# Filler matmuls placed in TensorE's idle gaps by the offline scheduler, to keep its clock from dropping

A Trainium2 kernel in Tile, reviewed for correctness before it was run.

## The reference

~~~python
import numpy as np
import jax
import jax.numpy as jnp
from jax import lax
D_MODEL = 1024
BATCH = 1
SEQ = 1024
DEPTH = 2
HEAD_DIM = 64
A_HEADS = D_MODEL // (4 * HEAD_DIM)
IDX_HEADS = 4
IDX_DIM = 64
DSA_TOPK = 256
B_HEADS = D_MODEL // (2 * HEAD_DIM)
B_WIDTH = B_HEADS * HEAD_DIM
DECAY_LORA = 64
AAA_LORA = 64
GATE_LORA = 128
GN_EPS = 64e-5
C_HEADS = D_MODEL // (4 * HEAD_DIM)
CMP_LEN = 32
CMP_STRIDE = 16
CMP_HID = 256
SEL_LEN = 64
SEL_TOPN = 16
WIN = 512
Q_BLOCK = 128
ROPE_THETA = 10000.0
NORM_EPS = 1e-6
NEG = -1e30
MIX_WIDTH = A_HEADS * HEAD_DIM + B_WIDTH + C_HEADS * HEAD_DIM
A_COLS = (A_HEADS * HEAD_DIM, HEAD_DIM, HEAD_DIM, IDX_HEADS * IDX_DIM, IDX_DIM, IDX_HEADS)
B_COLS = (B_WIDTH, B_WIDTH, B_WIDTH, DECAY_LORA, AAA_LORA, GATE_LORA)
C_COLS = (C_HEADS * HEAD_DIM, 6 * HEAD_DIM, 3 * C_HEADS)
IN_COLS = sum(A_COLS) + sum(B_COLS) + sum(C_COLS)
FFN_HIDDEN = ((8 * D_MODEL // 3 + 255) // 256) * 256
kernel_name = 'hymba_dsa_rwkv7_nsa_block'
def rms_norm(x, g, eps=NORM_EPS):
    xf = x.astype(jnp.float32)
    y = xf * lax.rsqrt(jnp.mean(xf * xf, axis=-1, keepdims=True) + eps)
    return (y * g.astype(jnp.float32)).astype(x.dtype)
def rope(x, pos):
    half = x.shape[-1] // 2
    inv = ROPE_THETA ** (-jnp.arange(half, dtype=jnp.float32) / half)
    ang = pos.astype(jnp.float32)[..., None] * inv
    cos, sin = jnp.cos(ang), jnp.sin(ang)
    xf = x.astype(jnp.float32)
    x1, x2 = xf[..., :half], xf[..., half:]
    return jnp.concatenate([x1 * cos - x2 * sin, x2 * cos + x1 * sin], axis=-1).astype(x.dtype)
def split_cols(z, sizes):
    return jnp.split(z, np.cumsum(sizes)[:-1].tolist(), axis=-1)
def attend(q, k, v, valid):
    s = jnp.einsum('bqhd,bqkd->bqhk', q, k, preferred_element_type=jnp.float32) * HEAD_DIM ** -0.5
    s = jnp.where(valid[:, :, None, :], s, -jnp.inf)
    p = jax.nn.softmax(s, axis=-1).astype(v.dtype)
    return jnp.einsum('bqhk,bqkd->bqhd', p, v)
def dsa_mixer(q, k, v, iq, ik, iw, q_g, k_g):
    B, T = q.shape[:2]
    pos = jnp.arange(T)
    q = rope(rms_norm(q, q_g), pos[:, None])
    k = rope(rms_norm(k, k_g), pos)
    iq = rope(iq, pos[:, None]).astype(jnp.float32)
    ik = rope(ik, pos).astype(jnp.float32)
    iw = iw.astype(jnp.float32)
    topk = min(DSA_TOPK, T // 4)
    def block(i):
        t0 = i * Q_BLOCK
        tq = t0 + jnp.arange(Q_BLOCK)
        qb = lax.dynamic_slice_in_dim(q, t0, Q_BLOCK, axis=1)
        iqb = lax.dynamic_slice_in_dim(iq, t0, Q_BLOCK, axis=1)
        iwb = lax.dynamic_slice_in_dim(iw, t0, Q_BLOCK, axis=1)
        score = jnp.einsum('bqh,bqhs->bqs', iwb,
                           jax.nn.relu(jnp.einsum('bqhd,bsd->bqhs', iqb, ik)))
        score = jnp.where(pos[None, None, :] <= tq[None, :, None], score, -jnp.inf)
        _, idx = lax.top_k(score, topk)
        ks = jax.vmap(lambda kb, ib: kb[ib])(k, idx)
        vs = jax.vmap(lambda vb, ib: vb[ib])(v, idx)
        return attend(qb, ks, vs, idx <= tq[None, :, None])
    o = lax.map(block, jnp.arange(T // Q_BLOCK))
    return jnp.moveaxis(o, 0, 1).reshape(B, T, A_HEADS * HEAD_DIM)
def rwkv7_mixer(zb, mu, w0, w2, a0, a2, g2, k_k, k_a, r_k, ln_w, ln_b):
    B, T, _ = zb.shape
    f32 = jnp.float32
    z_prev = jnp.pad(zb, ((0, 0), (1, 0), (0, 0)))[:, :-1]
    z = zb + (z_prev - zb) * mu
    r, k, v, wd, ad, gd = split_cols(z, B_COLS)
    w_log = -jax.nn.softplus(-(w0 + jnp.tanh(wd) @ w2).astype(f32)) - 0.5
    decay = jnp.exp(-jnp.exp(w_log))
    a = jax.nn.sigmoid((a0 + ad @ a2).astype(f32))
    g = jax.nn.sigmoid(gd) @ g2
    hs = lambda t: t.reshape(B, T, B_HEADS, HEAD_DIM)
    kk = hs((k * k_k).astype(f32))
    kk = kk / jnp.maximum(jnp.linalg.norm(kk, axis=-1, keepdims=True), 1e-12)
    k = hs(k.astype(f32) * (1.0 + (a - 1.0) * k_a))
    r, v, a, decay = hs(r.astype(f32)), hs(v.astype(f32)), hs(a), hs(decay)
    def step(S, inp):
        r_t, w_t, k_t, v_t, kk_t, a_t = inp
        sa = jnp.einsum('bhij,bhj->bhi', S, kk_t)
        S = (S * w_t[:, :, None, :] - sa[..., None] * (kk_t * a_t)[:, :, None, :]
             + v_t[..., None] * k_t[:, :, None, :])
        return S, jnp.einsum('bhij,bhj->bhi', S, r_t)
    xs = tuple(jnp.moveaxis(t, 1, 0) for t in (r, decay, k, v, kk, a))
    S0 = jnp.zeros((B, B_HEADS, HEAD_DIM, HEAD_DIM), f32)
    _, y = lax.scan(step, S0, xs)
    y = jnp.moveaxis(y, 0, 1)
    mean = jnp.mean(y, axis=-1, keepdims=True)
    var = jnp.mean((y - mean) ** 2, axis=-1, keepdims=True)
    y = ((y - mean) * lax.rsqrt(var + GN_EPS)).reshape(B, T, B_WIDTH) * ln_w + ln_b
    bonus = jnp.sum(r * k * r_k, axis=-1, keepdims=True) * v
    y = (y + bonus.reshape(B, T, B_WIDTH)) * g
    return y.astype(zb.dtype)
def nsa_mixer(q, kc, vc, ks, vs, kw, vw, gates, q_g, k_g, pe, w1, w2):
    B, T = q.shape[:2]
    f32 = jnp.float32
    pos = jnp.arange(T)
    scale = HEAD_DIM ** -0.5
    q = rope(rms_norm(q, q_g), pos[:, None])
    n_cmp = (T - CMP_LEN) // CMP_STRIDE + 1
    starts = np.arange(n_cmp) * CMP_STRIDE
    end_pos = starts + CMP_LEN - 1
    blk_idx = starts[:, None] + np.arange(CMP_LEN)[None, :]
    def compress(x, j):
        blk = x[:, blk_idx] + pe[j]
        h = jax.nn.gelu(blk.reshape(B, n_cmp, CMP_LEN * HEAD_DIM) @ w1[j])
        return h @ w2[j]
    k_cmp = rope(rms_norm(compress(kc, 0), k_g), jnp.asarray(end_pos))
    v_cmp = compress(vc, 1)
    s = jnp.einsum('bthd,bnd->bhtn', q, k_cmp, preferred_element_type=f32) * scale
    cmp_valid = jnp.asarray(end_pos)[None, :] <= pos[:, None]
    p = jax.nn.softmax(jnp.where(cmp_valid, s, NEG), axis=-1) * cmp_valid
    o_cmp = jnp.einsum('bhtn,bnd->bthd', p.astype(vc.dtype), v_cmp)
    n_blk = T // SEL_LEN
    sel_start = np.arange(n_blk) * SEL_LEN
    overlap = ((starts[:, None] <= sel_start[None, :] + SEL_LEN - 1)
               & (end_pos[:, None] >= sel_start[None, :])).astype(np.float32)
    imp = jnp.einsum('bhtn,nj->btj', p, jnp.asarray(overlap))
    blk = jnp.arange(n_blk)
    cur = pos // SEL_LEN
    admissible = blk[None, :] * SEL_LEN <= pos[:, None]
    forced = (blk[None, :] == 0) | (blk[None, :] == cur[:, None]) | (blk[None, :] == cur[:, None] - 1)
    imp = jnp.where(admissible, jnp.where(forced, jnp.inf, imp), -jnp.inf)
    top_n = min(SEL_TOPN, n_blk)
    _, sel = lax.top_k(imp, top_n)
    ks = rope(rms_norm(ks, k_g), pos)
    kw = rope(rms_norm(kw, k_g), pos)
    ks_blk = ks.reshape(B, n_blk, SEL_LEN, HEAD_DIM)
    vs_blk = vs.reshape(B, n_blk, SEL_LEN, HEAD_DIM)
    kw_pad = jnp.pad(kw, ((0, 0), (WIN, 0), (0, 0)))
    vw_pad = jnp.pad(vw, ((0, 0), (WIN, 0), (0, 0)))
    in_blk = jnp.arange(SEL_LEN)
    def block(i):
        t0 = i * Q_BLOCK
        tq = t0 + jnp.arange(Q_BLOCK)
        qb = lax.dynamic_slice_in_dim(q, t0, Q_BLOCK, axis=1)
        selb = lax.dynamic_slice_in_dim(sel, t0, Q_BLOCK, axis=1)
        kg = jax.vmap(lambda kb, ib: kb[ib])(ks_blk, selb).reshape(B, Q_BLOCK, top_n * SEL_LEN, HEAD_DIM)
        vg = jax.vmap(lambda vb, ib: vb[ib])(vs_blk, selb).reshape(B, Q_BLOCK, top_n * SEL_LEN, HEAD_DIM)
        kpos = (selb[..., None] * SEL_LEN + in_blk).reshape(B, Q_BLOCK, top_n * SEL_LEN)
        o_slc = attend(qb, kg, vg, kpos <= tq[None, :, None])
        kwb = lax.dynamic_slice_in_dim(kw_pad, t0, WIN + Q_BLOCK, axis=1)
        vwb = lax.dynamic_slice_in_dim(vw_pad, t0, WIN + Q_BLOCK, axis=1)
        wpos = t0 - WIN + jnp.arange(WIN + Q_BLOCK)
        wvalid = ((wpos[None, :] <= tq[:, None]) & (wpos[None, :] > tq[:, None] - WIN)
                  & (wpos[None, :] >= 0))
        sw = jnp.einsum('bqhd,bkd->bqhk', qb, kwb, preferred_element_type=f32) * scale
        sw = jnp.where(wvalid[None, :, None, :], sw, -jnp.inf)
        o_win = jnp.einsum('bqhk,bkd->bqhd', jax.nn.softmax(sw, axis=-1).astype(vwb.dtype), vwb)
        return o_slc, o_win
    o_slc, o_win = lax.map(block, jnp.arange(T // Q_BLOCK))
    unblock = lambda o: jnp.moveaxis(o, 0, 1).reshape(B, T, C_HEADS, HEAD_DIM)
    g = jax.nn.sigmoid(gates.astype(f32)).reshape(B, T, C_HEADS, 3)
    o = g[..., 0:1] * o_cmp + g[..., 1:2] * unblock(o_slc) + g[..., 2:3] * unblock(o_win)
    return o.reshape(B, T, C_HEADS * HEAD_DIM).astype(q.dtype)
def setup_inputs(seed: int = 0) -> dict:
    key = jax.random.key(seed)
    ks = iter(jax.random.split(key, 32))
    nrm = lambda shape, s: jax.random.normal(next(ks), shape, jnp.float32) * s
    L, D = DEPTH, D_MODEL
    return {
        'x': nrm((BATCH, SEQ, D), 1.0),
        'c': nrm((BATCH, D), 1.0),
        'ada_w': nrm((L, D, 6 * D), 0.5 * D ** -0.5),
        'ada_b': nrm((L, 6 * D), 0.01),
        'norm1_g': 1.0 + nrm((L, D), 0.02),
        'w_in': nrm((L, D, IN_COLS), D ** -0.5),
        'dsa_q_g': 1.0 + nrm((L, HEAD_DIM), 0.02),
        'dsa_k_g': 1.0 + nrm((L, HEAD_DIM), 0.02),
        'rwkv_mu': jax.random.uniform(next(ks), (L, sum(B_COLS)), jnp.float32),
        'rwkv_w0': nrm((L, B_WIDTH), 0.5),
        'rwkv_w2': nrm((L, DECAY_LORA, B_WIDTH), DECAY_LORA ** -0.5),
        'rwkv_a0': nrm((L, B_WIDTH), 0.1),
        'rwkv_a2': nrm((L, AAA_LORA, B_WIDTH), AAA_LORA ** -0.5),
        'rwkv_g2': nrm((L, GATE_LORA, B_WIDTH), GATE_LORA ** -0.5),
        'rwkv_k_k': 0.85 + nrm((L, B_WIDTH), 0.05),
        'rwkv_k_a': 1.0 + nrm((L, B_WIDTH), 0.05),
        'rwkv_r_k': nrm((L, B_HEADS, HEAD_DIM), 0.1),
        'rwkv_ln_w': 1.0 + nrm((L, B_WIDTH), 0.02),
        'rwkv_ln_b': nrm((L, B_WIDTH), 0.01),
        'nsa_q_g': 1.0 + nrm((L, HEAD_DIM), 0.02),
        'nsa_k_g': 1.0 + nrm((L, HEAD_DIM), 0.02),
        'nsa_pe': nrm((L, 2, CMP_LEN, HEAD_DIM), 0.02),
        'nsa_w1': nrm((L, 2, CMP_LEN * HEAD_DIM, CMP_HID), (CMP_LEN * HEAD_DIM) ** -0.5),
        'nsa_w2': nrm((L, 2, CMP_HID, HEAD_DIM), CMP_HID ** -0.5),
        'w_out': nrm((L, MIX_WIDTH, D), MIX_WIDTH ** -0.5),
        'norm2_g': 1.0 + nrm((L, D), 0.02),
        'ffn_wi': nrm((L, D, 2 * FFN_HIDDEN), D ** -0.5),
        'ffn_wo': nrm((L, FFN_HIDDEN, D), FFN_HIDDEN ** -0.5),
    }
def reference(x, c, ada_w, ada_b, norm1_g, w_in, dsa_q_g, dsa_k_g, rwkv_mu, rwkv_w0, rwkv_w2,
              rwkv_a0, rwkv_a2, rwkv_g2, rwkv_k_k, rwkv_k_a, rwkv_r_k, rwkv_ln_w, rwkv_ln_b,
              nsa_q_g, nsa_k_g, nsa_pe, nsa_w1, nsa_w2, w_out, norm2_g, ffn_wi, ffn_wo):
    B, T, _ = x.shape
    for l in range(DEPTH):
        mod = jax.nn.silu(c) @ ada_w[l] + ada_b[l]
        sh1, sc1, g1, sh2, sc2, g2 = jnp.split(mod[:, None, :], 6, axis=-1)
        h = rms_norm(x, norm1_g[l]) * (1.0 + sc1) + sh1
        z = h @ w_in[l]
        za, zb, zc = split_cols(z, (sum(A_COLS), sum(B_COLS), sum(C_COLS)))
        qa, ka, va, iq, ik, iw = split_cols(za, A_COLS)
        o_a = dsa_mixer(qa.reshape(B, T, A_HEADS, HEAD_DIM), ka, va,
                        iq.reshape(B, T, IDX_HEADS, IDX_DIM), ik, iw, dsa_q_g[l], dsa_k_g[l])
        o_b = rwkv7_mixer(zb, rwkv_mu[l], rwkv_w0[l], rwkv_w2[l], rwkv_a0[l], rwkv_a2[l], rwkv_g2[l],
                          rwkv_k_k[l], rwkv_k_a[l], rwkv_r_k[l], rwkv_ln_w[l], rwkv_ln_b[l])
        qc, kvc, gc = split_cols(zc, C_COLS)
        kc, vc, ksl, vsl, kwn, vwn = jnp.split(kvc, 6, axis=-1)
        o_c = nsa_mixer(qc.reshape(B, T, C_HEADS, HEAD_DIM), kc, vc, ksl, vsl, kwn, vwn, gc,
                        nsa_q_g[l], nsa_k_g[l], nsa_pe[l], nsa_w1[l], nsa_w2[l])
        mixed = jnp.concatenate([o_a, o_b, o_c], axis=-1) @ w_out[l]
        x = x + g1 * mixed
        h = rms_norm(x, norm2_g[l]) * (1.0 + sc2) + sh2
        gate, up = jnp.split(h @ ffn_wi[l], 2, axis=-1)
        x = x + g2 * ((jax.nn.silu(gate) * up) @ ffn_wo[l])
    return x
_first_inputs = setup_inputs
def setup_inputs(seed=0):
    import zlib
    import numpy as np
    out = dict(_first_inputs(seed))
    spreads = {}
    factors = {'ada_b': 3.811,
     'norm1_g': 7.633,
     'dsa_q_g': 64.0,
     'dsa_k_g': 64.0,
     'rwkv_a0': 6.86,
     'rwkv_k_k': 64.0,
     'rwkv_k_a': 5.074,
     'rwkv_ln_w': 64.0,
     'rwkv_ln_b': 64.0,
     'nsa_q_g': 64.0,
     'nsa_k_g': 64.0,
     'nsa_pe': 64.0,
     'norm2_g': 44.897,
     'rwkv_w0': 8.0,
     'rwkv_w2': 8.0,
     'nsa_w1': 4.254,
     'nsa_w2': 3.453}
    for name, (base, spread) in spreads.items():
        noise = np.random.default_rng([zlib.crc32(name.encode()), seed]).standard_normal(out[name].shape)
        drawn = base * np.exp(spread * noise) if base else spread * noise
        out[name] = jnp.asarray(drawn.astype(out[name].dtype))
    for name, factor in factors.items():
        out[name] = (out[name] * factor).astype(out[name].dtype)
    return out
_narrow_inputs = setup_inputs
def setup_inputs(seed=0):
    out = dict(_narrow_inputs(seed))
    wider = {'dsa_q_g': 8.71, 'dsa_k_g': 8.54, 'rwkv_k_k': 12.0, 'rwkv_ln_w': 12.0, 'rwkv_ln_b': 12.0}
    for name, times in wider.items():
        mean = out[name].mean()
        out[name] = (mean + times * (out[name] - mean)).astype(out[name].dtype)
    return out
_drawn_inputs = setup_inputs
def setup_inputs(seed=0):
    import zlib
    import numpy as np
    out = dict(_drawn_inputs(seed))
    spreads = {}
    factors = {}
    for name, (base, spread) in spreads.items():
        noise = np.random.default_rng([zlib.crc32(name.encode()), seed]).standard_normal(out[name].shape)
        drawn = base * np.exp(spread * noise) if base else spread * noise
        out[name] = jnp.asarray(drawn.astype(out[name].dtype))
    for name, factor in factors.items():
        out[name] = (out[name] * factor).astype(out[name].dtype)
    return out
~~~

## The kernel before

This version passed the check below.

Parts that the change does not touch are left out, as marked.

~~~python
import bisect
import heapq
import math
from contextlib import ExitStack
import numpy as np
import concourse.bacc as bacc
import concourse.bass as bass
import concourse.tile as tile
from concourse import mybir
from concourse._compat import with_exitstack
F32 = mybir.dt.float32
F32R = mybir.dt.float32r
BF16 = mybir.dt.bfloat16
I32 = mybir.dt.int32
I8 = mybir.dt.int8
AF = mybir.ActivationFunctionType
ALU = mybir.AluOpType
AX = mybir.AxisListType
PSUM = bass.MemoryType.PSUM
DRAM = bass.MemoryType.DRAM
L = 2
T = 1024
D = 1024
HF = 512
NB = 8
KT = 8
FH = 2816
NHT = FH // 128
TOPK = 256
NEG = -1e30
BIG = 3e38
EXPH = math.exp(-0.5)
NCMP = 63
A0, B0, C0 = 0, 708, 2500
A_Q, A_K, A_V, A_IQ, A_IK, A_IW = 0, 256, 320, 384, 640, 704
B_R, B_K, B_V, B_WD, B_AD, B_GD = (B0 + o for o in (0, 512, 1024, 1536, 1600, 1664))
C_Q, C_KC, C_VC, C_KS, C_VS, C_KW, C_VW, C_G = (C0 + o for o in (0, 256, 320, 384, 448, 512, 576, 640))
def _cols(*pairs):
    return [c for s, n in pairs for c in range(s, s + n)]
FT = [
# ... lines 41 to 49 left out
FTI = {n: i for i, (n, _) in enumerate(FT)}
TMC = _cols((A_V, 64), (C_VS, 64), (C_VW, 64), (A_IW, 4), (C_G, 12))
TMW = 208
VEC = {}
# ... lines 54 to 59 left out
NV = _o
MU = {"gd": 12, "i2": 13, "i3": 14}
for _p in range(4):
    MU[f"r{_p}"], MU[f"k{_p}"], MU[f"v{_p}"] = _p, 4 + _p, 8 + _p
CN = {}
# ... lines 65 to 70 left out
NCN = _o
def consts():
# ... lines 73 to 92 left out
    n = np.tile(np.arange(64)[None, :], (8, 1))
# ... lines 94 to 107 left out
def lay_out(inp):
    f = lambda n: np.asarray(inp[n])
    A = {}
# ... lines 111 to 178 left out
class Weave:
# ... lines 180 to 251 left out
    def lifetimes(self):
# ... lines 253 to 258 left out
        for scope, ev in self.events.items():
            peak = {}
            at = ev[-1][0]
            for step, tag, n in reversed(ev):
                while at > step:
                    p.peak[scope, at] = dict(peak)
                    at -= 1
                peak[tag] = max(0, peak.get(tag, 0) + n)
            for at in range(at, -1, -1):
                p.peak[scope, at] = dict(peak)
            for step, tag, n in ev:
                s = p.need.setdefault((scope, step), {}).setdefault(tag, [0, 0])
# ... lines 271 to 273 left out
        for h in self.tiles:
            scope, step = h.first
            if h.scope != scope:
                for at in range(step + 1):
                    k = p.keep.setdefault((scope, at), {})
                    k[h.tag] = k.get(h.tag, 0) + 1
        return p
    def fits(self, s):
        need = self.plan.need.get((s.scope, s.step), {})
        free = {tag: n - self.used.get(tag, 0) for tag, n in self.bufs.items()}
        if all(n[1] <= 0 for n in need.values()):
            return True
        if any(free[tag] < n[1] for tag, n in need.items()):
            return False
        rest = [(self.plan.peak.get((o.scope, o.step), {}), self.due.get(o.scope, {}),
                 self.plan.keep.get((o.scope, o.step), {})) for o in self.live if o.step and o is not s]
        due = dict(self.due.get(s.scope, {}))
        for tag, n in need.items():
            free[tag] -= n[0]
            due[tag] = due.get(tag, 0) + n[0]
        rest.append((self.plan.peak.get((s.scope, s.step + 1), {}), due, self.plan.keep.get((s.scope, s.step + 1), {})))
        rest.sort(key=lambda r: sum(r[2].values()))
        while rest:
            for r in rest:
                if all(n <= free[tag] for tag, n in r[0].items()):
                    for tag, n in r[1].items():
                        free[tag] += n
                    for tag, n in r[2].items():
                        free[tag] -= n
                    rest.remove(r)
                    break
            else:
                return False
        return True
    def when(self, w):
        if w is None:
            return self.now()
        if isinstance(w, (int, float)):
            return self.now() + w
        if not isinstance(w, (tuple, list)):
            w = (w,)
        return max(self.ready.get(a.tensor.name, 0.0) for a in w)
    def add(self, prio, gen, scope=None):
        c = self.cur
        c.children += 1
        self.live.append(Stream(prio, self.now(), len(self.live) + 1e-3, gen, scope or (c.scope, "child", c.children)))
    def enter(self, *scope):
        self.cur.enter(scope)
    def run(self, *streams):
        for p, g in streams:
            self.add(p, g)
        n = idle = 0
        while self.live:
            now = self.now()
            ready = sorted((s for s in self.live if s.time <= now + 1e-9), key=lambda s: (s.prio, s.turn))
            s = next((s for s in ready if not self.plan or self.fits(s)), None)
            if idle > 1000 and ready:
                s = ready[0]
            if s is None:
                later = [s.time for s in self.live if s.time > now + 1e-9]
                if later:
                    self.free["PE"] = min(later)
                    continue
                idle = 2000
                continue
            self.cur = s
            try:
                w = next(s.gen)
            except StopIteration:
                self.live.remove(s)
                continue
            n += 1
            s.time, s.turn = self.when(w), n
            idle += 1
            if not isinstance(w, (int, float)):
                s.step += 1
                idle = 0
class Plan:
    pass
LAT = {"PE": 0.21, "V": 0.05, "S": 0.06, "G": 0.06, "D": 0.0}
OVER = {"V": 0.078, "S": 0.05, "G": 0.04}
def cost_of(key, name, aps, kw):
    n = max(x.free_size() if callable(x.free_size) else x.free_size for x in aps[:2])
    psum = any(x.space == PSUM for x in aps)
    acc = "accum_out" in kw
    if key == "V":
        more = 0.055 if len(aps) - acc - (name in ("scalar_tensor_tensor", "tensor_tensor", "tensor_tensor_scan",
                                                   "copy_predicated", "tensor_tensor_reduce")) > 2 else 0.0
        if name in ("tensor_reduce", "reduce_max", "reciprocal", "transpose", "tensor_tensor_reduce"):
            return 0.15 + n / 960.0 + (0.085 if acc else 0.0), False
        if acc or psum:
            return 0.15 + more + n / 960.0 + (0.085 if acc else 0.0), False
        if name == "memset":
# ... lines 367 to 369 left out
        if name == "tensor_tensor_scan":
            return 0.17 + n / 487.0, True
        far = any(x.ap[-1][0] > 2 for x in aps)
        return 0.15 + more + n / (600.0 if far else 960.0), True
    if key == "S":
        return (0.16 if psum else 0.2) + n / 1200.0 + 0.09 * (len(aps) - 2), False
    if key == "G":
        if name == "tensor_tensor":
            return 0.18 + n / (461.0 if all(x.ap[-1][0] for x in aps[1:]) else 570.0), True
        return 0.11 + n / 1220.0, name != "memset"
    a, b = aps[:2]
    plain = all(len(x.ap) <= 2 and x.ap[0][1] == 128 for x in (a, b))
    return 0.375 if plain else 0.63, False
class Timed:
    def __init__(self, eng, key, weave, program):
        self.eng, self.key, self.weave, self.program = eng, key, weave, program
    def __getattr__(self, name):
        f = getattr(self.eng, name)
        def call(*a, **k):
            a, k = [flat(x) for x in a], {n: flat(x) for n, x in k.items()}
            aps = [x for x in a + list(k.values()) if isinstance(x, bass.AP)]
            outs = [aps[0]] + ([k["accum_out"]] if "accum_out" in k else [])
            c, port = cost_of(self.key, name, aps, k)
            n = max(x.free_size() if callable(x.free_size) else x.free_size for x in aps[:2])
            self.weave.issue(self.key, 2.0 + n / 390.0 if self.key == "D" else c, aps, outs)
            if self.program is not None:
                self.program.add(self.key, name, a, k, aps, outs, c, port=port)
            else:
                f(*a, **k)
        return call
class Born:
    def __init__(self, pool, shape, dt, name, tag, place):
        self.pool, self.shape, self.dt, self.name, self.tag, self.place = pool, shape, dt, name, tag, place
        self.recs, self.before, self.constant = [], None, False
class Rec:
    __slots__ = ("key", "name", "a", "k", "cost", "deps", "n", "users", "pe", "func", "port", "prio", "scope")
def spread(offset, dims, unit):
    m = (1 << unit) - 1
    for step, count in dims:
        have = 1
        while step and have < count:
            more = min(have, count - have)
            m |= m << (more * step * unit)
            have += more
    return m << (offset * unit)
def first_row(ap):
    row = 1
    for x in ap.tensor.shape[1:]:
        row *= x
    return ap.offset // row
class Program:
    def __init__(self):
        self.recs, self.born, self.places, self.masks = [], {}, {}, {}
        self.touched = {}
    def bear(self, ap, pool, shape, dt, name, tag, place):
        b = self.born[ap.tensor.name] = Born(pool, shape, dt, name, tag, place)
        b.before = self.places.get(place)
        self.places[place] = b
    def region(self, ap, born):
        key = (ap.offset, ap.ap, str(ap.dtype), born.pool == "dram", tuple(ap.tensor.shape))
        got = self.masks.get(key)
        if got is None:
            if born.pool == "dram":
                got = (1, spread(ap.offset, ap.ap, 1))
            else:
                row = 1
                for x in ap.tensor.shape[1:]:
                    row *= x
                unit = {BF16: 2, I8: 1}.get(ap.dtype, 4)
                p, c = divmod(ap.offset, row)
                step, count = ap.ap[0]
                parts = spread(p, [(step // row, count)], 1)
                got = (parts, spread(c, ap.ap[1:], unit))
            self.masks[key] = got
        return got
    def add(self, key, name, a, k, aps, outs, cost, pe=None, port=False):
        r = Rec()
        r.key, r.name, r.a, r.k, r.cost, r.pe, r.port = key, name, a, k, cost, pe, port
        r.n, r.deps, r.users = len(self.recs), set(), []
        r.prio, r.scope = self.weave.cur.prio, self.weave.cur.scope
        r.func = a[2] if key == "S" and name == "activation" else None
        wrote = {id(x) for x in outs}
        for ap in aps:
            born = self.born.get(ap.tensor.name)
            if born is None:
                continue
            writes = id(ap) in wrote or (ap is aps[0])
            own = self.touched.setdefault(ap.tensor.name, ([], []))
            if born.pool == "ps":
                hit = False
                for e, w, eng in own[0]:
                    if w or writes:
                        r.deps.add(e)
                        hit = True
                if writes:
                    own[0].clear()
                if not hit and born.before is not None:
                    r.deps.update(born.before.recs)
                own[0].append((r.n, writes, key))
            else:
                p, m = self.region(ap, born)
                hit = False
                for side in ((0, 1) if writes else (0,)):
                    keep = []
                    for e in own[side]:
                        if e[1] & p and e[2] & m and e[0] != r.n:
                            r.deps.add(e[0])
                            hit = True
                            if writes and not e[1] & ~p and not e[2] & ~m:
                                continue
                        keep.append(e)
                    own[side][:] = keep
                if not hit and born.before is not None:
                    r.deps.update(born.before.recs)
                if writes:
                    assert not born.constant
                    own[0].append((r.n, p, m))
                elif born.pool != "const" or len(born.recs) < 400:
                    own[1].append((r.n, p, m))
                else:
                    born.constant = True
            born.recs.append(r.n)
        r.deps.discard(r.n)
        self.recs.append(r)
    def order(self):
        recs, chip, LATER = self.recs, Chip(), 100
        size, seen, place = {}, {}, []
        for r in recs:
            size[r.scope] = size.get(r.scope, 0) + 1
        for r in recs:
            k = seen[r.scope] = seen.get(r.scope, -1) + 1
            by = SHIFTS.get(r.scope, (0,))
            place.append((r.n + by[k * len(by) // size[r.scope]], r.n))
        rank = [n for _, n in sorted(place)]
        pos = [0] * len(recs)
        for k, n in enumerate(rank):
            pos[n] = k
        kinds, begun = {}, set()
        missing = [len(r.deps) for r in recs]
        for r in recs:
            for d in r.deps:
                recs[d].users.append(r.n)
        ready = {e: [] for e in ENGINES}
        coming = {e: [] for e in ENGINES}
        at = [0.0] * len(recs)
        for r in recs:
            if not missing[r.n]:
                heapq.heappush(coming[r.key], (0.0, pos[r.n]))
        out = []
        while len(out) < len(recs):
            best = None
            for e in ENGINES:
                t = chip.free[e]
                if not ready[e]:
                    if not coming[e]:
                        continue
                    t = max(t, coming[e][0][0])
                while coming[e] and coming[e][0][0] <= t:
                    q = heapq.heappop(coming[e])[1]
                    heapq.heappush(ready[e], q)
                    if e == "PE":
                        heapq.heappush(kinds.setdefault(Chip.shape_of(recs[rank[q]]), []), q)
                q = ready[e][0]
                if e == "PE" and Chip.shape_of(recs[rank[q]]) != chip.shape:
                    same = kinds.get(chip.shape)
                    while same and same[0] in begun:
                        heapq.heappop(same)
                    if same and same[0] - q <= LATER:
                        q = same[0]
                r = recs[rank[q]]
                s = max(chip.start(r), at[r.n])
                if s > t + 0.1 and r.port:
                    for m in heapq.nsmallest(8, ready[e])[1:]:
                        r = recs[rank[m]]
                        if not r.port and t + r.cost < s + 0.1:
                            q, s = m, max(t, at[r.n])
                            break
                if best is None or s < best[0]:
                    best = (s, e, q)
            s, e, q = best
            if ready[e][0] == q:
                heapq.heappop(ready[e])
            else:
                ready[e].remove(q)
                heapq.heapify(ready[e])
            if e == "PE":
                begun.add(q)
            n = rank[q]
            end = chip.put(recs[n], s)
            out.append((s, n))
            for u in recs[n].users:
                v = recs[u]
                at[u] = max(at[u], chip.after(recs[n], v, s, end))
                missing[u] -= 1
                if not missing[u]:
                    heapq.heappush(coming[v.key], (at[u], pos[u]))
        self.span = max(chip.free.values())
        self.starts = {n: s for s, n in out}
        out.sort()
        return [recs[n] for _, n in out]
    def issue(self, tc, order, pools, inputs):
        nc = tc.nc
        engines = {"PE": nc.tensor, "V": nc.vector, "S": nc.scalar, "G": nc.gpsimd, "D": nc.sync}
        made = {}
        def real(x):
            if not isinstance(x, bass.AP):
                return x
            name = x.tensor.name
            t = made.get(name)
            if t is None:
                b = self.born.get(name)
                if b is None:
                    t = inputs[name]
                elif b.tag is None:
                    t = pools[b.pool].tile(b.shape, b.dt, name=b.name)
                else:
                    t = pools[b.pool].tile(b.shape, b.dt, name=b.name, tag=b.tag, bufs=1)
                made[name] = t
            h = t.tensor if t.dtype == x.dtype else t.bitcast(x.dtype).tensor
            return bass.AP(tensor=h, offset=x.offset, ap=x.ap)
        with tc.manual_schedule():
            for r in order:
                getattr(engines[r.key], r.name)(*[real(x) for x in r.a], **{n: real(x) for n, x in r.k.items()})
SHIFTS = {
    (('F', 0, 0), 'child', 2): (-298,), (('F', 0, 1), 'child', 1): (-20,), (('F', 0, 1), 'child', 2): (-55,),
    (('F', 1, 0), 'child', 1): (-226,), (('F', 1, 1), 'child', 1): (14,), (('first', 'child', 1), 'child', 1): (51,),
    'first': (-798,), (('D', 0, 0), 'child', 3): (35,), (('D', 0, 0), 'child', 6): (24,),
    (('D', 0, 0), 'child', 7): (-109,), (('D', 0, 0), 'child', 8): (-15,), (('D', 0, 0), 'child', 9): (10,),
    (('D', 0, 1), 'child', 3): (-6,), (('D', 0, 1), 'child', 5): (-63,), (('D', 0, 1), 'child', 6): (150,),
    (('D', 0, 1), 'child', 7): (-257,), (('D', 0, 1), 'child', 8): (-565,), (('D', 0, 1), 'child', 9): (26,),
    (('D', 1, 0), 'child', 3): (2,), (('D', 1, 0), 'child', 5): (4,), (('D', 1, 0), 'child', 6): (28,),
    (('D', 1, 0), 'child', 7): (-40,), (('D', 1, 0), 'child', 8): (-83,), (('D', 1, 0), 'child', 9): (2,),
    (('D', 1, 1), 'child', 3): (97,), (('D', 1, 1), 'child', 5): (5,), (('D', 1, 1), 'child', 6): (-129,),
    (('D', 1, 1), 'child', 7): (-50,), (('D', 1, 1), 'child', 9): (-16,),
    ((('D', 0, 0), 'child', 1), 'child', 1): (-351,), ((('D', 0, 1), 'child', 1), 'child', 1): (22,),
    ((('D', 1, 0), 'child', 1), 'child', 1): (48,), ((('D', 1, 1), 'child', 1), 'child', 1): (-11,),
    (('D', 0, 0), 'child', 1): (9,), (('D', 1, 0), 'child', 1): (33,), ('att', 0, 'A', 0): (1,),
    ('att', 0, 'A', 1): (-237,), ('att', 0, 'A', 2): (-1,), ('att', 0, 'A', 4): (21,), ('att', 0, 'A', 6): (-41,),
    ('att', 0, 'A', 7): (6,), ('att', 0, 'C', 0): (-27,), ('att', 0, 'C', 2): (15,), ('att', 0, 'C', 4): (4,),
    ('att', 0, 'C', 6): (15,), ('att', 0, 'C', 7): (84,), ('att', 1, 'A', 0): (4,), ('att', 1, 'A', 1): (128,),
    ('att', 1, 'A', 2): (438,), ('att', 1, 'A', 3): (105,), ('att', 1, 'A', 4): (-348,), ('att', 1, 'A', 5): (150,),
    ('att', 1, 'A', 6): (163,), ('att', 1, 'A', 7): (-249,), ('att', 1, 'C', 1): (-76,), ('att', 1, 'C', 2): (-8,),
    ('att', 1, 'C', 3): (-3,), ('att', 1, 'C', 4): (-54,), ('att', 1, 'C', 6): (-384,), ('att', 1, 'C', 7): (23,),
    (('D', 0, 0), 'child', 10): (33,), (('D', 0, 0), 'child', 2): (-32,), (('D', 0, 1), 'child', 10): (-24,),
    (('D', 0, 1), 'child', 2): (222,), (('D', 0, 1), 'child', 4): (8,), (('D', 1, 0), 'child', 10): (30,),
    (('D', 1, 0), 'child', 4): (-2,), (('D', 1, 1), 'child', 10): (8,), (('D', 1, 1), 'child', 2): (2,),
    (('D', 1, 1), 'child', 4): (4,), (('rw', 0, 0, 0), 'child', 1): (-24,), (('rw', 0, 0, 1), 'child', 1): (-30,),
    (('rw', 0, 1, 0), 'child', 1): (23,), (('rw', 0, 1, 1), 'child', 1): (-175,),
    (('rw', 0, 2, 1), 'child', 1): (14,), (('rw', 0, 3, 0), 'child', 1): (37,),
    (('rw', 0, 3, 1), 'child', 1): (-175,), (('rw', 1, 0, 0), 'child', 1): (93,),
    (('rw', 1, 0, 1), 'child', 1): (1066,), (('rw', 1, 1, 0), 'child', 1): (-83,),
    (('rw', 1, 1, 1), 'child', 1): (355,), (('rw', 1, 2, 0), 'child', 1): (5,),
    (('rw', 1, 2, 1), 'child', 1): (-236,), (('rw', 1, 3, 0), 'child', 1): (10,),
    (('rw', 1, 3, 1), 'child', 1): (260,), ('rw', 0, 0, 0): (3,), ('rw', 0, 2, 1): (-2,), ('rw', 0, 3, 1): (-7,),
    ('rw', 1, 0, 1): (-12,), ('rw', 1, 1, 0): (-55,), ('rw', 1, 2, 1): (5,), ('rw', 1, 3, 0): (-49,),
    ('rw', 1, 1, 1): (-42,), ('rw', 1, 2, 0): (-1,), ('rw', 1, 3, 1): (-72,), ('first', 'child', 2): (22,),
    ('first', 'child', 5): (11,), ('first', 'child', 9): (151,), (('F', 1, 0), 'child', 2): (-347,),
    (('F', 1, 1), 'child', 2): (-652,), ('F', 0, 0): (-99,), ('F', 0, 1): (2,), ('F', 1, 0): (6,),
    ('F', 1, 1): (109,), ('first', 'child', 3): (-2,), (('F', 1, 0), 'child', 3): (16,),
    (('F', 1, 1), 'child', 3): (550,),
}
ENGINES = ("PE", "V", "S", "G", "D")
class Chip:
    STRETCH, LOW, HIGH = 3.413, 0.55, 0.85
    def __init__(self):
        self.free = {e: 0.0 for e in ENGINES}
        self.cells = [[0.0] * 4 for _ in range(4)]
        self.shape = 4, 4
        self.port, self.wire, self.table, self.ring = 0.0, 0.0, None, [0.0] * 8
        self.stretch, self.work, self.over, self.slow, self.lost = 0, 0.0, 0.0, False, 0.0
    @staticmethod
    def shape_of(r):
        rows, cols, _ = r.pe
        return rows[1] - rows[0], cols[1] - cols[0]
    def start(self, r):
        t = self.free[r.key]
        if r.key == "PE":
            rows, cols, _ = r.pe
            shape = self.shape_of(r)
            part, changed = shape != (4, 4), shape != self.shape
# ... lines 650 to 655 left out
    def put(self, r, s):
        if r.key == "PE":
            rows, cols, c = r.pe
            while s >= (self.stretch + 1) * self.STRETCH:
                share, self.work = (self.work + min(self.over, self.STRETCH)) / self.STRETCH, 0.0
                self.over = max(0.0, self.over - self.STRETCH)
                self.slow = share < (self.HIGH if self.slow else self.LOW)
                self.stretch += 1
            shape = self.shape_of(r)
            part, changed = shape != (4, 4), shape != self.shape
            more = 0.105 if changed and not part else 0.0
            step = c if not part or r.a[1].dtype != F32 else c / 2
            if part and changed:
                step += 0.05
            if part and cols[1] - cols[0] == 1:
                step = 0.014
            share = 1.0 if not part else (rows[1] - rows[0]) * (cols[1] - cols[0]) / 16.0
            if self.slow:
                self.lost += c * (share if share > 0.3 else 0.3)
                c, step = c * 2, step * 2
            self.work += c if not part else c * max(0.3, share)
            if not part or step < 0.05:
                for i in range(*rows):
                    self.cells[i][cols[0]:cols[1]] = [s + c + more] * (cols[1] - cols[0])
            self.shape = shape
            self.free["PE"] = s + step + more
            return s + c
        if r.key == "D":
            self.free["D"] = s + r.cost
            size = r.a[0].free_size() * r.a[0].partition_size() * 4
            self.wire = max(self.wire, s + r.cost) + size / 390e3
# ... lines 687 to 691 left out
        if r.port:
            self.port = s + c
        self.free[r.key] = s + c - OVER[r.key]
        return s + c
    def after(self, r, u, s, end):
        if r.key == u.key:
            return s if r.key == "PE" else end + 0.035 if r.key != "D" else end
        return end + LAT[r.key]
def open_pools(ctx, tc):
    return dict(const=ctx.enter_context(tc.tile_pool(name="const", bufs=1)),
                s=ctx.enter_context(tc.tile_pool(name="s", bufs=1)),
                sm=ctx.enter_context(tc.tile_pool(name="sm", bufs=1)),
                ps=ctx.enter_context(tc.tile_pool(name="ps", bufs=8, space=PSUM)),
                dram=ctx.enter_context(tc.tile_pool(name="dram", bufs=1, space=DRAM)))
@with_exitstack
def trace(ctx: ExitStack, tc: tile.TileContext, A, out, layers=L, plan=None, program=None):
# ... lines 708 to 710 left out
    def new(pool, shape, dt, name, tag=None, bufs=1):
# ... lines 712 to 714 left out
        if tag is None:
            t = pools[pool].tile(list(shape), dt, name=name)
        else:
            t = pools[pool].tile(list(shape), dt, name=name, tag=tag, bufs=1)
        if program is not None:
            program.bear(t, pool, list(shape), dt, name, tag, (pool, tag or name))
        return t
    SB = dict(s=50, d=34, w=8)
    SG = {n: "w" for n in ("wraw", "wlo", "whi")} if "w" in SB else {}
# ... lines 724 to 726 left out
    AHEAD, RAWA = 2, 2
    PT = {'mm':'mm','tm':'mm','ss':'mm','rb':'mm','xt':'mm','out':'mm'}
    PB = dict(ps=6,mm=2)
    wv = Weave({**SB, **PB}, plan)
    if program is not None:
        program.weave = wv
    V, S, G, SY = (Timed(e, k, wv, program) for e, k in ((nc.vector, "V"), (nc.scalar, "S"), (nc.gpsimd, "G"), (nc.sync, "D")))
    PE = nc.tensor
# ... lines 735 to 738 left out
    def slot(name, dt=F32):
        tag = SG.get(name, "s")
        name = nm(name)
        return wv.tile(tag, lambda tag: new("s", [128, 1024 if dt == BF16 else HF], dt, name, tag))
    def pst(name="ps"):
        tag = PT.get(name, "ps")
        name = nm(name)
        return wv.tile(tag, lambda tag: new("ps", [128, HF], F32, name, tag))
# ... lines 747 to 749 left out
    K = {}
# ... lines 751 to 954 left out
    LH = [(l, h) for l in range(layers) for h in range(2)]
# ... lines 956 to 1001 left out
    LEAD = {("D", 1, 1): 2, ("F", 1, 1): 2}
    class Lead:
# ... lines 1004 to 1025 left out
        def dense(self, consume):
            t = slot("lead")
            yield from dense(self.act, KT, lambda ps: S.copy(t, ps))
            self.left.append((t, consume))
        def end(self, get):
            if not self.n:
                return (yield from get())[0]
# ... lines 1033 to 1088 left out
    LY = []
# ... lines 1090 to 1172 left out
    SPL = 1
# ... lines 1174 to 1582 left out
    def attend(l, b, kind, q12, vcol, blocks, bias, s0, gate, po, st, final):
# ... lines 1584 to 1592 left out
        P = []
# ... lines 1594 to 1662 left out
    def nsa(l, b, q12):
# ... lines 1664 to 1667 left out
        P = slot("pc")
# ... lines 1669 to 1753 left out
    NBUF = 3
# ... lines 1755 to 1792 left out
    def rw_unit(l, p, hf):
# ... lines 1794 to 1884 left out
        LT = lambda hh, j, i: Am[hh][i][halves[i], j * 128:j * 128 + 64]
# ... lines 1886 to 1889 left out
        W = slot("W")
# ... lines 1891 to 1982 left out
        for j in range(4):
            for hh in range(2):
                for i in range(2):
                    mm(py[halves[i], ct_(hh, j)], Am[hh][i][:, j * 128 + 64:j * 128 + 128], UV[i][:, ct_(hh, j)],
                       start=j == 0 and hh == 0, stop=False, skip_group_check=True)
        yield sd
        for c in range(8):
            j, par = divmod(c, 2)
            mm(py[halves[par], j * 128:(j + 1) * 128], pT[:, c * 64:(c + 1) * 64],
               v4(sd[c // 4])[:, c % 4], start=False, stop=True, skip_group_check=True)
        S.copy(yy, py)
        y8 = yy.rearrange("p (g n) -> p g n", g=8)
# ... lines 1995 to 2015 left out
    def rw_worker(tasks, mine=lambda t: True):
        while tasks:
            if not mine(tasks[0]):
                yield 2.0
                continue
            l, p, h = tasks.pop(0)
            wv.enter("rw", l, p, h)
# ... lines 2023 to 2028 left out
    NG = 4
# ... lines 2030 to 2034 left out
    def items_F(l, h):
# ... lines 2036 to 2038 left out
        for grp in groups:
# ... lines 2040 to 2044 left out
            for fo in range(KT):
                yield A["wo"][l, fo][:, grp[0]:grp[0] + len(grp), :], len(grp) * 128
    def ffn(l, h):
        yield from until(*[("att", k, l, b) for k in "CA" for b in range(4 * h, 4 * h + 4)],
# ... lines 2049 to 2054 left out
        for i, fo in out_order(l, h):
            if len(act) < (4 if i == 0 else KT):
                act += [load_o(k) for k in range(len(act), 4 if i == 0 else KT)]
                if i is None:
                    yield act[3]
            if i != 0 and not lead:
                yield from until(("mod", l, 2))
                lead = Lead(("F", l, h), gains(l, "n2", 32), mod[l][:, 24:32])
            if len(xt) <= fo:
                xt.append(slot("x"))
                SY.dma_start(xt[fo], xsp[l, h][fo])
# ... lines 2066 to 2072 left out
        get = urgent(norm(xt, sqs, lead.a, lead.b))
        act, left = None, lead.n
        for grp in groups:
            av = []
            last = grp is groups[-1] and l + 1 < layers
            for j in grp:
# ... lines 2079 to 2084 left out
                for consume in (c_g, c_u):
                    if left:
                        left -= 1
                        yield from lead.dense(consume)
                        continue
                    if not act:
                        act = yield from lead.end(get)
                    yield from dense(act, KT, consume)
            if last:
                yield from until(("mod", l + 1, 0))
                sqs, lead = Squares(), Lead(("D", l + 1, h), gains(l + 1, "n1", 8), mod[l + 1][:, 0:8])
            for fo in range(KT):
                def c_x(ps, fo=fo, last=last):
                    V.scalar_tensor_tensor(xt[fo], ps, mod[l][:, 40 + fo:41 + fo], xt[fo], op0=ALU.mult, op1=ALU.add)
                    if last:
                        lead.add(xt[fo])
                        sqs.add(xt[fo])
                yield from dense(av, len(av), c_x)
                if grp is groups[-1] and l + 1 == layers and fo == KT // 2 - 1:
                    wv.add(PR["main"] - 0.5, store(h, xt, 0))
# ... lines 2105 to 2110 left out
            t0 = (4 * h + j) * 128
            yield xt[4 * kh + 3]
            ps = pst("out")
            for q in range(4):
                transpose(ps[:, q * 128:(q + 1) * 128], xt[4 * kh + q][:, j * 128:(j + 1) * 128])
            r = slot("ot")
            if j % 2:
                V.tensor_copy(r, ps)
            else:
                S.copy(r, ps)
            SY.dma_start(out[t0:t0 + 128, kh * 512:(kh + 1) * 512], r)
    seq = [("D", 0, 0), ("D", 0, 1)]
    for l in range(layers):
        for h in range(2):
            seq.append(("F", l, h))
            if l + 1 < layers:
                seq.append(("D", l + 1, h))
    feed = Feed([i for k, l, h in seq for i in (items_D(l, h) if k == "D" else items_F(l, h))])
    PR = dict(**{} or dict(index=1, topk=0, cmp=2, att=2, rw=3, rw2=4, lora=2, mod=7, main=8))
    GATE = 0
    NA = 1
    X = {}
    blocks = new("const", [128, 128], F32R, "blocks")
    def consts_():
        yield from until(("mod", 0, 0))
        for x in halves:
            S.activation(blocks[:, x], K["blkw"][:, x.start // 4:x.start // 4 + 1].to_broadcast([128, 64]), AF.Copy)
        for dt, *names in ((BF16, "mask"), (BF16, "msi", "cmpv"), (BF16, "cmpb"), (BF16, "rst"), (I8, "lev", "levT")):
            conv(dt, *names)
            yield
        z = slot("zero")
        G.memset(z, 0.0)
        for t in invs:
            for n, at in ((128, 0), (2, 128 * HF)):
                SY.dma_start(bass.AP(tensor=t.tensor, offset=t.offset + at, ap=[[HF, n], [1, HF]]), z[:n])
    def start(h):
        if h:
            yield from until(("k3",0,0))
        xt, sqs = yield from load_x(h)
        yield from until(("mod", 0, 0))
        act = yield from urgent(norm(xt, sqs, gains(0, "n1", 8), mod[0][:, 0:8]))()
        def get():
            yield from ()
            return act
        X[0, h] = spills(0, h, xt), get
        flags.add(("pre", h))
    def main():
        for kind, l, h in seq:
            wv.enter(kind, l, h)
            yield 0.0
            if kind == "D":
                if l == 0:
                    yield from until(("pre", h))
                yield from proj(l, h, *X.pop((l, h)))
            else:
                X[l + 1, h] = yield from ffn(l, h)
    def mods():
        yield from until(("v0",0,0))
        for l in range(layers):
            for rnd in range(3):
                if l == 1 and rnd == 0:
                    yield from until(("rw",0,0,1))
                if l or rnd:
                    yield from mod_round(l, rnd, 4 if l == 0 else 2)
    aq = [t for l in range(layers) for h in range(2) for t in
# ... lines 2176 to 2181 left out
def block_kernel(tc, A, out, layers=L):
    class Found(Exception):
        pass
    plan, program = None, None
    for program in (None, Program()):
        nc = bacc.Bacc("TRN2", target_bir_lowering=False, num_devices=1)
        B = {n: nc.dram_tensor(n, a.shape, F32, kind="ExternalInput").ap() for n, a in A.items()}
        o = nc.dram_tensor("o", out.shape, F32, kind="ExternalOutput").ap()
        try:
            with tile.TileContext(nc) as first:
                plan = trace(first, B, o, layers, plan, program)
                raise Found
        except Found:
            pass
    inputs = {B[n].tensor.name: a for n, a in A.items()}
    inputs[o.tensor.name] = out
    with ExitStack() as ctx:
        program.issue(tc, program.order(), open_pools(ctx, tc), inputs)
_NAMES = ["x", "cT", "ada", "vec", "win", "wtm", "w1", "w2", "rwa", "rg2", "wout", "wi", "wo", "const", "cos", "sin"]
def kernel(**inputs):
# ... lines 2202 to 2208 left out
    for n in _NAMES:
        arrays[f"in_{n}_dram"] = arr[n]
        A[n] = nc.dram_tensor(f"in_{n}_dram", arr[n].shape, _mybir.dt.from_np(arr[n].dtype), kind="ExternalInput").ap()
    out = nc.dram_tensor("out_0_dram", (T, D), F32, kind="ExternalOutput").ap()
# ... lines 2213 to 2217 left out
~~~

## The change

The scheduler in `Program.order` now looks for gaps of at least 0.8 µs ahead of a TensorE instruction and fills them with throwaway bf16 matmuls, so that the activity monitor keeps the array at full clock. Each filler multiplies two constants already in SBUF (`msi` and part of `mask`). It writes either the bank of a PSUM tile that is about to be started, or the unused upper 256 columns of a live attention output bank. `issue` emits the fillers in time order among the real instructions, and nothing reads their results.

~~~diff
--- before.py
+++ after.py
@@ -419,9 +419,9 @@
     return ap.offset // row
 class Program:
     def __init__(self):
         self.recs, self.born, self.places, self.masks = [], {}, {}, {}
-        self.touched = {}
+        self.touched, self.warm = {}, ()
     def bear(self, ap, pool, shape, dt, name, tag, place):
         b = self.born[ap.tensor.name] = Born(pool, shape, dt, name, tag, place)
         b.before = self.places.get(place)
         self.places[place] = b
@@ -514,10 +514,11 @@
         at = [0.0] * len(recs)
         for r in recs:
             if not missing[r.n]:
                 heapq.heappush(coming[r.key], (0.0, pos[r.n]))
-        out = []
-        while len(out) < len(recs):
+        out, ends, left = [], {}, len(recs)
+        self.fills, self.outputs = 0, [b for b in self.born.values() if b.name.startswith("po_")]
+        while left:
             best = None
             for e in ENGINES:
                 t = chip.free[e]
                 if not ready[e]:
@@ -551,23 +552,56 @@
                 heapq.heappop(ready[e])
             else:
                 ready[e].remove(q)
                 heapq.heapify(ready[e])
+            n = rank[q]
             if e == "PE":
                 begun.add(q)
-            n = rank[q]
-            end = chip.put(recs[n], s)
+                s = max(s, self.fill(chip, out, ends, s, [rank[m] for m in [q] + ready[e] + [m for _, m in coming[e]]]))
+            left -= 1
+            end = ends[n] = chip.put(recs[n], s)
             out.append((s, n))
             for u in recs[n].users:
                 v = recs[u]
                 at[u] = max(at[u], chip.after(recs[n], v, s, end))
                 missing[u] -= 1
                 if not missing[u]:
                     heapq.heappush(coming[v.key], (at[u], pos[u]))
         self.span = max(chip.free.values())
-        self.starts = {n: s for s, n in out}
-        out.sort()
-        return [recs[n] for _, n in out]
+        self.starts = {n: s for s, n in out if isinstance(n, int)}
+        out.sort(key=lambda x: x[0])
+        return [recs[n] if isinstance(n, int) else n for _, n in out]
+    WAIT, REST = 0.8, 0.35
+    def fill(self, chip, out, ends, s, coming):
+        t = chip.free["PE"]
+        if s - t < self.WAIT or not all(x in ends for a in self.warm for x in self.born[a.tensor.name].recs[:2]):
+            return s
+        r, x = self.recs[coming[0]], None
+        for n in coming:
+            first = self.recs[n]
+            b = self.born[first.a[0].tensor.name]
+            old = b.before.recs if b.before is not None else []
+            if b.recs[0] == n and all(m in ends and ends[m] + 0.3 < t for m in old):
+                x, n = first.a[0], 512
+                break
+        else:
+            for b in self.outputs:
+                if b.recs[0] in ends and any(m not in ends for m in b.recs):
+                    x, n = self.recs[b.recs[0]].a[0], 256
+        if x is None:
+            return s
+        c = n / 2400.0 + 0.0136
+        bank = bass.AP(tensor=x.tensor, offset=512 - n, ap=[[512, 128], [1, n]])
+        f = Rec()
+        f.key, f.a, f.pe = "PE", (bank, self.warm[0], self.warm[1][:, :n]), ((0, 4), (0, 4), c)
+        while True:
+            at = chip.start(f)
+            if at + c * (2 if chip.slow else 1) + self.REST > s:
+                break
+            chip.put(f, at)
+            out.append((at, f.a))
+            self.fills += 1
+        return max(s, chip.start(r))
     def issue(self, tc, order, pools, inputs):
         nc = tc.nc
         engines = {"PE": nc.tensor, "V": nc.vector, "S": nc.scalar, "G": nc.gpsimd, "D": nc.sync}
         made = {}
@@ -588,8 +622,11 @@
             h = t.tensor if t.dtype == x.dtype else t.bitcast(x.dtype).tensor
             return bass.AP(tensor=h, offset=x.offset, ap=x.ap)
         with tc.manual_schedule():
             for r in order:
+                if isinstance(r, tuple):
+                    nc.tensor.matmul(*[real(x) for x in r], start=True, stop=True, skip_group_check=True)
+                    continue
                 getattr(engines[r.key], r.name)(*[real(x) for x in r.a], **{n: real(x) for n, x in r.k.items()})
 SHIFTS = {
     (('F', 0, 0), 'child', 2): (-298,), (('F', 0, 1), 'child', 1): (-20,), (('F', 0, 1), 'child', 2): (-55,),
     (('F', 1, 0), 'child', 1): (-226,), (('F', 1, 1), 'child', 1): (14,), (('first', 'child', 1), 'child', 1): (51,),
@@ -2137,8 +2174,10 @@
             S.activation(blocks[:, x], K["blkw"][:, x.start // 4:x.start // 4 + 1].to_broadcast([128, 64]), AF.Copy)
         for dt, *names in ((BF16, "mask"), (BF16, "msi", "cmpv"), (BF16, "cmpb"), (BF16, "rst"), (I8, "lev", "levT")):
             conv(dt, *names)
             yield
+        if program is not None:
+            program.warm = K["msi"], K["mask"][:, 128:640]
         z = slot("zero")
         G.memset(z, 0.0)
         for t in invs:
             for n, at in ((128, 0), (2, 128 * HF)):
~~~

## The check

The check is the build for the chip, then a run in the instruction-level simulator with its race detector on. The run must end, and the outputs must be finite and agree with the reference within bounds. The ways it can end:

A. it passes
B. a data race: two accesses to the same memory (SBUF, PSUM or DRAM) that nothing orders, a PSUM bank conflict among them
C. a semaphore race: a wait that different increments can meet, or an increment or clear that is not ordered with a wait and can change what the wait sees
D. deadlock or hang: instructions wait on each other for ever, whether the build finds the cycle, the simulator stops, or the run times out
E. NaN or inf turns up in an output or on the way
F. wrong values: finite, but they differ from the reference by more than the check allows
G. a read of memory that was never written or still holds another tile's data, or an access out of bounds
H. the build refuses the kernel: no space, an operand or instruction that the hardware rules do not allow, or a check of the builder such as low-precision accumulation
I. the chip stops the program with an error

## The review, before the run

**Filler into a live `po_` bank (least trust).** When no waiting TensorE record opens a fresh tile, the `else` branch takes an output tile. Its condition is `b.recs[0] in ends and any(m not in ends for m in b.recs)`, so the first record is scheduled and others are still to come. The filler's AP starts at `offset=512 - n` with n = 256, which is columns 256 to 511 on all 128 partitions. Four heads of 64 features by 128 queries need 256 columns on 128 partitions, so the data probably does not overlap.

The accumulate state does overlap. Every filler is issued with `start=True, stop=True, skip_group_check=True`. The Trainium skill's PSUM page says that a first matmul clears the written-bits of the whole 2 KiB bank on each quadrant it writes, not only of its own columns. The filler therefore clears the bits for columns 0 to 255 in all four quadrants. The next `start=False` matmul of `po` then overwrites the partial sum instead of adding to it.

The kernel already depends on this rule. `py` is started with `start=j == 0 and hh == 0`, and its other columns rely on bits which that one start cleared. The simulator follows the bits, and the earlier version passed.

`attend(..., po, st, final)` receives its accumulator from outside, with what look like a started state and a last flag. This suggests that key blocks, and for NSA several branches, add into one bank over a long time. Gaps of 0.8 µs are likely there, while scores, exponentials and transposes are prepared. Losing earlier key blocks gives finite wrong rows. `skip_group_check=True` silences the group check. The body of `attend` is not shown. If every PV group ran as an unbroken burst, fillers would fall only between groups and do no harm.

**Filler into a fresh bank.** `b.recs[0] == n` and `ends[m] + 0.3 < t` for every record of `b.before` put the old tile's accesses earlier in time, and so earlier in emission. The real first write follows on TensorE and must already cope with stale bits. This is safe if its output is an fp32 view. A bf16 view would break the `[512, 128]` partition step. The visible transposes into `ps` are written straight to fp32 tiles.

**Bank conflicts.** The filler goes through `real(x)` to the same Tile tensor, so Tile orders it against VectorE and ScalarE readers of that bank, disjoint columns included. It can delay a reader but should not race.

**Warm operands.** The test asks only that the first two records of each constant are in `ends`, not that they ended before `t`. A filler dated at `t` could in principle be sorted ahead of a conversion dated inside the gap. The second record of `msi` is probably its first use in RWKV, long after the conversion, with TensorE work between. That makes this unlikely. The operands appear to be 128 by 128 and 128 by 512 in bf16, which is legal.

**Order and counts.** `left` replaces `len(out)`, so fillers do not end the loop early. `out.sort(key=lambda x: x[0])` is stable and insertion order is topological, so ties are safe. `starts` drops the tuple entries. The filler loop ends because each `chip.put` advances TensorE's free time. No semaphore is written by hand, and a filler waits only on earlier instructions, so no cycle appears.

**Slots.** A filler that creates a tile does so after the old tile's last access. A `po` filler comes before that tile's last record. Neither changes the order of tiles within a tag.

**Numerics.** If `mask` holds `NEG`, a sum of 128 products stays near 1.3e32, which is finite, and nothing should read it.

Chances: A 0.22, B 0.04, C 0.01, D 0.03, E 0.03, F 0.57, G 0.05, H 0.05, I 0.00.

Forecast: F

## The result

The version gave wrong values.

~~~text
output 0 (1, 1024, 1024): relative error 1.710e-01 (under 2e-2 is asked for); farthest at (0, 799, 581): 1595.117431640625 for -1200.8292236328125
~~~

## Why

The best-supported cause is the `else` branch of `Program.fill` together with the flags that `issue` gives every filler.

When a TensorE gap reaches `WAIT` (0.8 µs) and no waiting record opens a usable fresh bank, the branch takes an attention output tile:

`if b.recs[0] in ends and any(m not in ends for m in b.recs):`
`x, n = self.recs[b.recs[0]].a[0], 256`

This condition selects a `po_` tile that is in use: its first record is placed and at least one record is still to come. The filler covers `offset=512 - n`, that is columns 256 to 511, on 128 partitions. It is then emitted as

`nc.tensor.matmul(*[real(x) for x in r], start=True, stop=True, skip_group_check=True)`

The choice of columns protects data only. By the Trainium skill's page "PSUM — Partial Sum Buffer", a start matmul clears the written-bits of the whole 2 KiB bank on every 32-partition quadrant it writes. A bank holds 512 fp32 columns, and 128 partitions are four quadrants, so columns 0 to 255 lose their bits as well.

If the attention sum is still open, the order of events is:

1. A `po` matmul starts the group and later ones add to it. The bits of its columns are set.
2. TensorE is free at `t`, and its next real record starts at `s`, at least 0.8 µs later. Fillers go into this `po` bank and clear the bits. The old sums stay in memory.
3. The next `po` matmul with `start=False` finds the bits clear and overwrites. The earlier sums are lost.
4. The tile is read, and the attention rows go through `w_out`, the residual and the later FFN and layer.

Every value is a legitimate partial sum, so the result is finite: relative error 1.710e-01 against 2e-2. The element at (0, 799, 581) does not locate the damage, because every output column mixes all heads.

No other part of the check would object. TensorE executes the filler and the real matmul in order, so there is no race. `skip_group_check=True` keeps the group check away. The unchanged `py` code, as far as it is printed, suggests that the kernel already relies on bank-wide clearing: it uses `start=j == 0 and hh == 0` and leaves the other columns to the cleared bits. The version with that code passed.

The following lines do not explain the error: the count `left`, the sort with `key=lambda x: x[0]`, the filtered `starts`, and the setting of `program.warm`. A filler in a fresh bank comes after the old tile's records and before the new tile's first record. It would matter if a matmul of the new tile added into a quadrant where no start of that tile had cleared the bits first.

No repair is shown. A small one is to delete the `else` branch, so that `x` stays `None` and `fill` returns `s` when no fresh bank is available (not run). This removes the bit clearing rather than hiding it, at the price of some unfilled gaps. Dropping the start flag for `po` fillers alone would also leave the bits of columns 0 to 255 in place; it could serve as a repair only if those columns hold all of the output (not run).

The evidence leaves some points open. The body of `attend` is left out, so it is not shown that a `po` group stays open across a gap, or that `po` ends at column 256. If any output or denominator column lay at 256 or above, the filler would overwrite it directly. The number of fillers placed in `po` banks is not shown either. Deleting the branch would remove both variants (not run).

## On a chip

With the cause given above, it would give wrong numbers on a chip too. The Trainium skill's page "PSUM — Partial Sum Buffer" reports, measured on trn2, that a second start in the same bank and quadrant makes the first group's next accumulating matmul overwrite its sum, and that no error is raised. TensorE runs its matmuls in program order, so the emitted order would do the same harm there.

## The review in hindsight

The forecast was right. The deciding step was to separate the data from the accumulate state: "The filler therefore clears the bits for columns 0 to 255 in all four quadrants." It rested on three lines read together: the condition that picks a tile still in use, the AP on 128 partitions, and `start=True` in `issue`.

The `py` code gave support from inside the kernel, because, as far as it is printed, it counts on a start to clear the bits of columns which that start does not write. The review also gave the condition under which the kernel would pass, unbroken PV bursts, and kept 0.22 for a pass.

"so the data probably does not overlap" rests on a count of heads times features, and no printed line settles it. It was worded as a probability. A different layout would change the mechanism, but the result would most likely still be wrong values, so the forecast hardly depended on it.

## What to carry to other kernels

When dummy matmuls are added to a kernel, check the bank and quadrants they share, not only the columns they write. On trn2 a start flag clears the written-bits of the whole 2 KiB bank on each quadrant touched, so a start there between two matmuls of another group makes the later one overwrite that group's partial sums, without an error. Where the group check is switched off and TensorE keeps the order, this fault raises no error: it has to be found by reading the flags or by comparing values.
